# A change to a kernel

A Trainium2 kernel in Tile. Each change is traced through the code before it is run; then its result is given, and at the end why.

## The inputs

From the reference program:

~~~python
D_MODEL = 2048
BATCH = 1
SEQ = 512
DEPTH = 1
CHUNK = 64
HEAD_DIM = 128
N_HEADS_SB = 8
N_HEADS_FOX = 8
W_SB = N_HEADS_SB * HEAD_DIM
W_FOX = N_HEADS_FOX * HEAD_DIM
MIX_WIDTH = W_SB + W_FOX
IN_COLS = 3 * W_SB + 3 * W_FOX + N_HEADS_FOX
D_FF = 4 * D_MODEL
Q_BLOCK = 128
EPS = 1e-6
kernel_name = "hybrid_stickbreaking_fox_block"
_drawn_inputs = setup_inputs
def setup_inputs(seed: int = 0) -> dict:
    key = jax.random.key(seed)
    ks = jax.random.split(key, 12)
    f32 = jnp.float32
    x = jax.random.normal(ks[0], (BATCH, SEQ, D_MODEL), f32)
    g_attn = 1.0 + 0.05 * jax.random.normal(ks[1], (DEPTH, D_MODEL), f32)
    w_in = jax.random.normal(ks[2], (DEPTH, D_MODEL, IN_COLS), f32) * D_MODEL ** -0.5
    b_f = jax.random.uniform(ks[3], (DEPTH, N_HEADS_FOX), f32, 1.0, 4.0)
    g_out_sb = 1.0 + 0.05 * jax.random.normal(ks[4], (DEPTH, W_SB), f32)
    g_out_fox = 1.0 + 0.05 * jax.random.normal(ks[5], (DEPTH, W_FOX), f32)
    w_out = jax.random.normal(ks[6], (DEPTH, MIX_WIDTH, D_MODEL), f32) * MIX_WIDTH ** -0.5
    g_mlp = 1.0 + 0.05 * jax.random.normal(ks[7], (DEPTH, D_MODEL), f32)
    w_up = jax.random.normal(ks[8], (DEPTH, D_MODEL, D_FF), f32) * D_MODEL ** -0.5
    w_down = jax.random.normal(ks[9], (DEPTH, D_FF, D_MODEL), f32) * D_FF ** -0.5
    g_final = 1.0 + 0.05 * jax.random.normal(ks[10], (D_MODEL,), f32)
    return {"x": x, "g_attn": g_attn, "w_in": w_in, "b_f": b_f,
            "g_out_sb": g_out_sb, "g_out_fox": g_out_fox, "w_out": w_out,
            "g_mlp": g_mlp, "w_up": w_up, "w_down": w_down, "g_final": g_final}
def setup_inputs(seed=0):
    import zlib
    import numpy as np
    out = dict(_drawn_inputs(seed))
    spreads = {}
    factors = {}
    for name, (base, spread) in spreads.items():
        noise = np.random.default_rng([zlib.crc32(name.encode()), seed]).standard_normal(out[name].shape)
        drawn = base * np.exp(spread * noise) if base else spread * noise
        out[name] = __import__('jax').numpy.asarray(drawn.astype(out[name].dtype))
    for name, factor in factors.items():
        out[name] = (out[name] * factor).astype(out[name].dtype)
    return out
~~~

## The kernel

This version passes the check below. Parts that the changes do not touch are left out, as marked.

~~~python
from contextlib import ExitStack
import concourse.bass as bass
import concourse.tile as tile
from concourse import mybir
from concourse._compat import with_exitstack
from concourse.masks import make_identity
F32 = mybir.dt.float32
F32R = mybir.dt.float32r
AF = mybir.ActivationFunctionType
ALU = mybir.AluOpType
PSUM = bass.MemoryType.PSUM
P = 128
NT = 512
TB = NT // P
D = 2048
KC = D // P
NH = 8
DFF = 4 * D
EPS = 1e-6
SCALE = P ** -0.5
NEG = -1.0e30
WSB = NH * P
O1 = 6 * WSB
NU = DFF // P // 2
NV = 3 * P
# ... lines 26 to 28 left out
def block_kernel(ctx, tc, x, g_attn, w_in, b_f, g_out_sb, g_out_fox, w_out, g_mlp, w_up, w_down, g_final, y):
# ... lines 30 to 34 left out
    cp = ctx.enter_context(tc.tile_pool(name="const", bufs=1))
    wp = ctx.enter_context(tc.tile_pool(name="w", bufs=3))
    gates = cp.tile([P, TB, NH], F32, name="gates")
    cp.tile([P, 64], F32, name="pad0")
# ... lines 39 to 42 left out
    def split(hi, lo, src, scale=None):
        if scale is None:
            ins = act.copy(hi, src)
            lows[0] = dve.tensor_tensor(lo, src, hi.bitcast(F32), op=ALU.subtract)
        else:
            ins = act.mul(hi, src, scale)
            lows[0] = dve.scalar_tensor_tensor(lo, src, scale, hi.bitcast(F32), op0=ALU.mult, op1=ALU.subtract)
# ... lines 50 to 61 left out
    def rsqrt(out, v, a, b):
        act.activation(a, v, AF.Ln)
        act.activation(a, a, AF.Exp, scale=-0.5)
        dve.scalar_tensor_tensor(b, a, -0.5, v, op0=ALU.mult, op1=ALU.mult)
        dve.tensor_tensor(b, b, a, op=ALU.mult)
        dve.scalar_tensor_tensor(out, b, 1.5, a, op0=ALU.add, op1=ALU.mult)
    def row_rstd(ss, name):
        v = cp.tile([P, TB], F32, name=name + "v")
        dve.tensor_reduce(v, ss, axis=mybir.AxisListType.X, op=ALU.add)
        dve.tensor_scalar(v, v, 1.0 / D, EPS, op0=ALU.mult, op1=ALU.add)
        a = cp.tile([P, TB], F32, name=name + "a")
        b = cp.tile([P, TB], F32, name=name + "b")
        rsqrt(v, v, a, b)
        return v
    def u_tile(c):
        return tuple(up.tile([P, NT], F32R, tag=f"u{p}{c}", name=f"u{p}") for p in "hl")
    ident = cp.tile([P, P], F32, name="ident")
    make_identity(nc, ident)
    g_rows = cp.tile([KC, P], F32, name="g_rows")
    act.dma_start(g_rows, g_attn[0].rearrange("(h p) -> h p", p=P))
    act.preload_act_table_set("natural_log_exp_and_others")
    g_in = cp.tile([P, KC], F32, name="g_in")
    g_rest = cp.tile([P, KC + 2 * NH], F32, name="g_rest")
    g_up, g_sb, g_fx = g_rest[:, :KC], g_rest[:, KC:KC + NH], g_rest[:, KC + NH:]
    bf = cp.tile([P, NH], F32, name="bf")
    eps = cp.tile([P, 1], F32, name="eps")
    pool.memset(eps, EPS)
    cp.tile([P, 8], F32, name="pad1")
    sums = cp.tile([P, TB, 4], F32, name="ss1")
    ss1, last_sum, before_last = sums[:, :, :2], sums[:, 0, 2:3], sums[:, 1, 2:3]
    ss2 = cp.tile([P, TB, 4], F32, name="ss2")
    ss3 = cp.tile([P, TB, 4], F32, name="ss3")
# ... lines 94 to 102 left out
    h4 = [[form1.tile([P, 4, NT], F32R, tag=EARLY[2 * i + j], name=f"h{c}{i}") for j, c in enumerate("HL")] for i in range(KC // 4)]
    hH, hL = ([h4[k // 4][c][:, k % 4, :] for k in range(KC)] for c in range(2))
# ... lines 105 to 107 left out
    K8 = KC // 2
    def v_columns(h):
        return 2 * WSB + h * P if h < NH else o0 + 2 * WSB + (h - NH) * P
    class Plan:
        def __init__(self):
            self.jobs = []
        def at(self, t, f, *args):
            self.jobs.append((t, len(self.jobs), f, args))
        def run(self):
            for _, _, f, args in sorted(self.jobs, key=lambda j: j[:2]):
                f(*args)
    class Piece:
        def __init__(self, src, a, b):
            self.src, self.a, self.b = src, a, b
        def load(self):
            self.raw = wp.tile([P, self.a, self.b], F32, tag="wraw", name="wraw")
            sp.dma_start(self.raw, self.src)
        def source(self):
            return self.raw
        def cast(self):
            self.hi, self.lo = (w.rearrange("p (a b) -> p a b", a=self.a) for w in hi_lo(self.a * self.b))
            act.copy(self.hi, self.source())
        def low(self):
            lows[0] = dve.tensor_tensor(self.lo, self.source(), self.hi.bitcast(F32), op=ALU.subtract)
        def plan(self, plan, load, cast, low):
            plan.at(load, self.load)
            plan.at(cast, self.cast)
            plan.at(low, self.low)
            return self
    def q_piece(i, which, half):
        h = order[i]
        c0 = (o0 if h >= NH else 0) + h % NH * P + which * WSB
        return Piece(w_in[half * K8 * P:(half + 1) * K8 * P, c0:c0 + P].rearrange("(a p) c -> p a c", p=P), K8, P)
# ... lines 141 to 143 left out
    with ExitStack() as stage:
# ... lines 145 to 148 left out
        HALVES = slice(0, 4), slice(4, 8)
        x1 = vf.tile([P, 2, K8, 2 * P], F32, tag="e0", name="x1")
        x11, x21 = x1[:, 0], x1[:, 1]
        x12, f5 = (vf.tile([P, K8, 2 * P], F32, tag=f"e{i}", name=name) for i, name in ((1, "x12"), (2, "f5")))
        def bank(c):
            return vps["xyz".index(c)].tile([P, 2, NT], F32, tag=c, name=f"v{c}")
        def vtile(i):
            return vq[min(i, 1)].tile([P, K8, NV], F32, tag=f"q{i}", name=f"q{i}")
        def stored(i):
            return vq[0].tile([P, 2, NV], F32, tag=f"s{i}", name=f"s{i}")
# ... lines 159 to 162 left out
        plan = Plan()
# ... lines 164 to 166 left out
        def load_x(k, n):
# ... lines 168 to 174 left out
        def turn_x(k):
# ... lines 176 to 178 left out
        def x_high(k):
            act.mul(hH[k], turned[k], g_in[:, k:k + 1])
        def x_low(k):
            dve.scalar_tensor_tensor(hL[k], turned[k], g_in[:, k:k + 1], hH[k].bitcast(F32), op0=ALU.mult, op1=ALU.subtract)
        def x_more(k):
            act.mul(x1[:, :, k, :], turned[k].rearrange("p (s n) -> p s n", s=2), g_in[:, k:k + 1])
        def x_sum(k):
            g, a = g_in[:, k:k + 1], k - K8
            dve.scalar_tensor_tensor(f5[:, a, :], turned[k][:, 2 * P:], g, x21[:, a, :], op0=ALU.mult, op1=ALU.add)
            dve.tensor_scalar(x12[:, a, :], turned[k][:, :2 * P], g, None, op0=ALU.mult)
        def square_x(half, t):
            x_ = xt[half][:, :, t, :]
            act.activation(x_, x_, AF.Square, accum_out=ss1[:, t, half:half + 1])
        Y, Z = bank("y"), bank("z")
        first_ps = [Y[:, 0], Y[:, 1], Z[:, 0], Z[:, 1]]
# ... lines 194 to 228 stand in the diff
            s, j = int(name[0]) - 1, int(name[1]) - 1
            c0 = v_columns(order[2 if group == 1 else 8]) + j * NV
            for a in range(0, K8, 2):
                sp.dma_start(t_[:, a:a + 2], vrows[s][:, a:a + 2, c0:c0 + NV])
        plan.at(mm_at[6], load_quadrant, 1, "21", 0)
        TV = mm_at[KC - 1] + step - 0.2
        rows_ = xr.tile([KC + 2 * NH, P], F32, name="rows")
        def load_rows():
            i = 0
            for r in (g[0].rearrange("(h p) -> h p", p=P) for g in (g_mlp, g_out_sb, g_out_fox)):
                act.dma_start(rows_[i:i + r.shape[0], :], r)
                i += r.shape[0]
            act.dma_start(bf, b_f.to_broadcast([P, NH]))
# ... lines 242 to 256 stand in the diff
            if i == 0:
                first_v[0] = wp.tile([P, TB, 2 * P], F32, tag="wraw", name="v0")
            act.copy(first_v[0][:, 2 * i:2 * i + 2], ps[:, :, :2 * P])
# ... lines 260 to 267 stand in the diff
                self.a, self.b, self.first = 2, NV, first
                self.names = {1: ("11",), 2: ("21",), 3: ("22",), 5: ("11", "12", "11"), 6: ("11", "22", "11"),
                              4: ("21", "21", "11"), 7: ("12", "22", "12")}[p]
            def source(self):
                return quads[self.group][self.names[0]][:, self.a0:self.a0 + 2]
            def sum(self):
                out, u, v = (quads[self.group][n][:, self.a0:self.a0 + 4] for n in self.names)
                dve.tensor_tensor(out, u, v, op=ALU.subtract)
            def left(self, k):
                p = self.p
                if p in (1, 2, 4):
                    i, j = {1: (0, 0), 2: (1, 0), 4: (1, 1)}[p]
                    return [h[k + i * K8][:, j * 2 * P:(j + 1) * 2 * P] for h in (hH, hL)]
                return [h[:, k, :] for h in S[p]]
            def multiply(self):
                ps = self.T[0]
                for t in range(2):
                    ts = slice(t * P, (t + 1) * P)
                    for i in range(2):
                        k = self.a0 + i
                        lh, ll = self.left(k)
                        mm3(ps[:, t, :NV], lh[:, ts], ll[:, ts], self.hi[:, i, :], self.lo[:, i, :],
                            self.first and k == 0, k == K8 - 1)
# ... lines 291 to 297 stand in the diff
                w = Product(p, group, a, T, new is not None)
# ... lines 299 to 306 stand in the diff
        def last_sum_of_x(a):
            f = wp.tile([P, 4, 2 * P], F32, tag="wraw", name="f3")
            dve.tensor_tensor(f, x12[:, a], x11[:, a], op=ALU.subtract)
            f3.append(f)
        def form_tiles(p):
            if p == 3:
                t_ = vf.tile([P, 2, K8, 2 * P], F32R, tag="e0", name="s3")
                S[p] = [t_[:, 0], t_[:, 1]]
            else:
                S[p] = [vf.tile([P, K8, 2 * P], F32R, tag=f"e{i}", name=f"s{p}") for i in PLACES[p]]
        def form_source(p, i):
            return f3[i] if p == 3 else {5: f5, 6: x11, 7: x21}[p][:, HALVES[i]]
        def form_high(p, i):
            if i == 0:
                form_tiles(p)
# ... lines 322 to 331 stand in the diff
            for i in range(2):
                act.mul(out[:, i, :], T[0][:, i, :NV], r1s[0][:, t0 + i:t0 + i + 1])
        def added(name, T, t0, group, j):
            out = keep[name]
            for i in range(2):
# ... lines 337 to 349 stand in the diff
            xr_cm.__exit__(None, None, None)
            vq.append(stage.enter_context(tc.tile_pool(name="vq1", bufs=1, side="right", reuse_waits="tile")))
            for name, i in (("11", 1), ("12", 2), ("22", 3)):
                load_quadrant(1, name, i)
        plan.at(TV + 3.6, open_quads)
        for group in (1, 2):
# ... lines 356 to 365 stand in the diff
            plan.at(t + 4 * TP + 0.6, saved, "12", lambda: stored(0), T["y"], 0)
            product(4, group, X4, t + 4 * TP, "x")
            product(7, group, T["y"], t + 5 * TP)
            plan.at(t + 6 * TP + 0.5, added, "22", T["y"], 2, group, 1)
            plan.at(t + 6 * TP + 0.5, saved, "21", third, T["y"], 2)
            plan.at(t + 6 * TP + 1.9, added, "21", X4, 2, group, 0)
# ... lines 372 to 381 stand in the diff
                plan.at(t + 7 * TP - 1.0, load_quadrant, 2, "22", 3)
        first_piece.plan(plan, TV + 13 * TP, TV + 14 * TP - 3.5, TV + 14 * TP - 1.5)
        plan.run()
# ... lines 385 to 387 left out
    class acc:
        @staticmethod
        def tile(*args, **kwargs):
            acc_turn[0] += 1
            return accs[1 - acc_turn[0] % 2].tile(*args, **kwargs)
# ... lines 393 to 397 left out
    with tc.tile_pool(name="att", bufs=1, side="right", reuse_waits="tile") as at, \
            tc.tile_pool(name="attp", bufs=1, space=PSUM, reuse_waits="tile") as atp:
# ... lines 400 to 408 left out
        r1, fl = r1s[0], gates
        u_of, v_of, ps_of, now = {}, {}, {}, {}
        plan = Plan()
# ... lines 412 to 416 left out
        def widen_r1():
            w = now["rw"] = at.tile([P, NT], F32, tag="uh4", name="rw")
            for t in range(TB):
                dve.tensor_copy(w[:, t * P:(t + 1) * P], r1[:, t:t + 1].to_broadcast([P, P]))
# ... lines 421 to 424 left out
        def gates_1():
            for t in range(TB):
                dve.scalar_tensor_tensor(fl[:, t, :], fl[:, t, :], r1[:, t:t + 1], bf, op0=ALU.mult, op1=ALU.add)
            dve.tensor_copy(utri, tri)
            dve.tensor_copy(onesr, one)
        def gates_2():
            act.activation(fe, fl, AF.Abs)
            act.activation(fe, fe, AF.Exp, scale=-1.0)
            act.activation(fe, fe, AF.Ln, bias=1.0)
# ... lines 434 to 441 left out
        def gates_4():
            act.copy(cq, now["cps"][:, :, :NH])
            dve.tensor_tensor(cq, cq, now["cps"][:, :, NH:], op=ALU.add)
# ... lines 445 to 452 left out
        def project(i, which, piece, half, k0, k1):
            if half == 0 and k0 == 0:
                ps_of[i, which] = acc.tile([P, NT], F32, tag="acc", name="accq")
            for a in range(k0, k1):
                k = half * K8 + a
                mm3(ps_of[i, which], piece.hi[:, a, :], piece.lo[:, a, :], hH[k], hL[k], k == 0, k == KC - 1)
        def scale_u(i, which):
            f = now["qf"] = at.tile([P, NT], F32, tag="uh4", name="qf")
            ps = ps_of.pop((i, which))
            if which:
                dve.tensor_tensor(f, ps, rb, op=ALU.mult)
            else:
                dve.scalar_tensor_tensor(f, ps, SCALE, rb, op0=ALU.mult, op1=ALU.mult)
# ... lines 466 to 473 left out
        def load_v(n):
            group, i = [(0, 0), (1, 0), (1, 1), (1, 2), (2, 0), (2, 1), (2, 2)][n]
            now["vr"] = at.tile([P, TB, 2 * P], F32, tag="vr", name="vr")
            sp.dma_start(now["vr"], vd[group][:, :, i * 2 * P:(i + 1) * 2 * P])
        def high_v(n):
            v_of[n] = v_tiles()
            if n == 0:
                for t in range(TB):
                    act.mul(v_of[n][0][:, t], now["vr"][:, t], r1[:, t:t + 1])
            else:
                act.copy(v_of[n][0], now["vr"])
        def low_v(n):
            vh, vl = v_of[n]
            if n == 0:
                for t in range(TB):
                    dve.scalar_tensor_tensor(vl[:, t], now["vr"][:, t], r1[:, t:t + 1], vh[:, t].bitcast(F32), op0=ALU.mult, op1=ALU.subtract)
            else:
                dve.tensor_tensor(vl, now["vr"], vh.bitcast(F32), op=ALU.subtract)
# ... lines 492 to 497 left out
        class Head:
# ... lines 499 to 508 left out
            def plan_sb(self, plan, t):
# ... lines 510 to 513 left out
                def soft():
                    act.activation(self.w, self.w, AF.Exp, scale=-1.0)
                    act.activation(self.w, self.w, AF.Ln, bias=1.0)
                def maxed():
                    dve.scalar_tensor_tensor(self.w, self.s, 0.0, self.w, op0=ALU.max, op1=ALU.add)
                    causal(self.w, ALU.is_gt, 0.0)
                def scan():
                    for r in rows(self.w):
                        dve.tensor_tensor_scan(r[:, ::-1], r[:, ::-1], r[:, ::-1], 0.0, op0=ALU.add, op1=ALU.max)
                    dve.tensor_tensor(self.w, self.s, self.w, op=ALU.subtract)
                def weights():
                    act.activation(self.w, self.w, AF.Exp)
# ... lines 526 to 528 left out
            def plan_fox(self, plan, t):
                h = self.h - NH
                def load():
                    self.cb = at.tile([P, NT], F32, tag="ul5", name="cb")
                    sp.dma_start(self.cb, ckd[h:h + 1, :].to_broadcast([P, NT]))
                def start():
                    w = self.w = wide("w")
                    for i, r in enumerate(rows(self.s)):
                        dve.scalar_tensor_tensor(rows(w)[i], r, cq[:, i, h:h + 1], self.cb[:, :(i + 1) * P], op0=ALU.add, op1=ALU.add)
                    causal(w, ALU.is_ge, NEG)
                def maxed():
                    ml = at.tile([P, P], F32, tag="ml", name="ml")
                    self.mx, self.l = ml[:, :TB], ml[:, 16:16 + TB]
                    for i, r in enumerate(rows(self.w)):
                        dve.tensor_reduce(self.mx[:, i:i + 1], r, axis=mybir.AxisListType.X, op=ALU.max)
                    dve.tensor_scalar(self.mx, self.mx, -1.0, None, op0=ALU.mult)
                def soft():
                    for i, r in enumerate(rows(self.w)):
                        act.activation(r, r, AF.Exp, bias=self.mx[:, i:i + 1], accum_out=self.l[:, i:i + 1])
                def scale():
                    dve.reciprocal(self.l, self.l)
                    for i, r in enumerate(rows(self.w)):
                        dve.tensor_scalar(r, r, self.l[:, i:i + 1], None, op0=ALU.mult)
                for dt, f in ((-4.0, load), (10.85, start), (14.6, maxed), (16.8, soft), (20.1, scale)):
# ... lines 553 to 564 left out
                    both = at.tile([P, 2, 1280], F32R, tag="ws", name="p_last")
# ... lines 566 to 569 left out
            def product(self):
                v, hs = v_of[self.i // 2], slice(self.i % 2 * P, (self.i % 2 + 1) * P)
                if self.i == 2 * NH - 1:
                    oq = atp.tile([P, 1536], F32, tag="s", name="oq")
                    self.o, self.q = oq[:, :NT], oq[:, NT:2 * NT]
                else:
                    self.o, self.q = atp.tile([P, NT], F32, tag="o", name="o"), None
                for j in range(TB):
                    n = NT - j * P
                    js = slice(OFF_T[j], OFF_T[j] + n)
                    last_heads[0] = mm3(self.o[:, j * P:], v[0][:, j, hs], v[1][:, j, hs], self.ph[:, js], self.pl[:, js], j == 0, j == TB - 1)
# ... lines 581 to 603 left out
            def norm_1(self):
                act.activation(self.ra, self.q, AF.Ln, scale=1.0 / P, bias=eps)
                act.activation(self.ra, self.ra, AF.Exp, scale=-0.5)
            def norm_2(self):
                gv = g_sb[:, self.h:self.h + 1] if self.h < NH else g_fx[:, self.h - NH:self.h - NH + 1]
                sq, va, ra = self.sq, self.va, self.ra
                dve.scalar_tensor_tensor(sq, self.q, P * EPS, ra, op0=ALU.add, op1=ALU.mult)
                dve.tensor_tensor(sq, sq, ra, op=ALU.mult)
                dve.scalar_tensor_tensor(va, sq, -3.0 * P, ra, op0=ALU.add, op1=ALU.mult)
                dve.scalar_tensor_tensor(mixed[:, self.h, :], self.os, gv, va, op0=ALU.mult, op1=ALU.mult)
        class WeightSums:
            def __init__(self, m, ds, place):
                self.m, self.ds, self.place, self.n = m, ds, place, len(ds) * NT
            def load(self, sides=(0, 1)):
                if 0 in sides:
                    self.b = self.place()
                    self.q = [self.b[:, i] for i in range(4)]
                for s in sides:
                    src = w_out[(2 * self.m + s) * P:(2 * self.m + s + 1) * P].rearrange("p (j c) -> p j c", j=2)
                    sp.dma_start(self.b[:, 2 * s:2 * s + 2], src[:, :, self.ds[0] * NT:self.ds[0] * NT + self.n])
            def high(self, i):
                self.both = at.tile([P, 2, NT], F32R, tag="thi", name="tboth")
                act.copy(self.both[:, 0], self.q[(0, 2)[i]][:, :NT])
            def low(self, i):
                dve.tensor_tensor(self.both[:, 1], self.q[(0, 2)[i]][:, :NT], self.both[:, 0].bitcast(F32), op=ALU.subtract)
                sp.dma_start(wraws[i][:, self.m // 2, :, self.m % 2], self.both.bitcast(F32))
            def sum(self, i):
                out, u, v = ((0, 1, 0), (1, 3, 1), (3, 3, 0), (2, 2, 3))[i]
                dve.tensor_tensor(self.q[out], self.q[u], self.q[v], op=ALU.subtract)
            def high_6(self):
                self.hi = at.tile([P, 2, NT], F32R, tag="thi", name="thi")[:, 0]
                act.copy(self.hi, self.q[3][:, :NT])
            def low_6(self):
                t2 = self.q[3][:, :NT]
                dve.tensor_tensor(t2.bitcast(F32R), t2, self.hi.bitcast(F32), op=ALU.subtract)
                sp.dma_start(whigh[:, self.m // 2, self.m % 2], self.hi.bitcast(F32))
            def store(self, q0=0, q1=4):
                sp.dma_start(wsums[:, self.m // 2, q0:q1, self.ds[0]:self.ds[0] + len(self.ds), self.m % 2],
# ... lines 642 to 662 stand in the diff
            if step == 0 and t == 0:
                banks = [accs[1].tile([P, NT], F32, tag="acc", name="accv") for _ in range(2)]
                now["v"] = [banks[t_ // 2][:, t_ % 2 * 2 * P:(t_ % 2 + 1) * 2 * P] for t_ in range(TB)]
            ts = slice(t * P, (t + 1) * P)
            for i in range(4):
                k = 4 * step + i
                mm3(now["v"][t], hH[k][:, ts], hL[k][:, ts], pieces[step].hi[:, i, :], pieces[step].lo[:, i, :],
                    k == 0 and t % 2 == 0, k == KC - 1)
        def take_last_values():
            vh, vl = v_of[NH - 1] = v_tiles()
            for t in range(TB):
                split(vh[:, t, :], vl[:, t, :], now["v"][t], r1[:, t:t + 1])
            last_heads[2] = lows[0]
        TRI, TPER = 0.681, 27.05
        heads = [Head(i) for i in range(2 * NH)]
        T0 = 0.0
        begin_ = [T0 - 21.8] + [T0 + 0.0 + TPER * n for n in range(2 * NH)]
        for n in range(2 * NH + 1):
            t = TPER * n
            i_s, i_o = n - 1, n - 2
            if n < 2 * NH:
                pieces = []
                for a, (which, hf) in enumerate(((0, 0), (0, 1), (1, 0), (1, 1))):
                    if n + a == 0:
                        pieces.append(first_piece)
                        continue
                    cast, low = ((-11.7, -6.9), (0.3, 5.4), (5.6, 10.9), (12.45, 13.95))[a]
                    if n == 1 and a == 0:
                        cast, low = -7.0, -5.0
                    if n == 0:
                        cast, low = ((0, 0), (0.3, 1.5), (3.0, 5.0), (10.9, 13.0))[a]
                    pieces.append(q_piece(n, which, hf).plan(plan, t + cast - 16, t + cast, t + low))
# ... lines 695 to 697 left out
                for a, k0, k1, dt in marks:
                    plan.at(t + dt, project, n, (0, 0, 1, 1)[a], pieces[a], a % 2, k0, k1)
                for which, dt in ((0, 21.4), (1, TPER + 0.3)):
# ... lines 701 to 703 left out
            else:
                pieces = []
                for a in range(4):
                    c = v_columns(order[2 * NH - 2])
                    k0 = 4 * a
                    w = Piece(w_in[k0 * P:(k0 + 4) * P, c:c + 2 * P].rearrange("(a p) c -> p a c", p=P), 4, 2 * P)
                    cast, low = ((-11.7, -6.9), (0.3, 3.3), (9.0, 10.0), (13.0, 14.5))[a]
                    pieces.append(w.plan(plan, t + cast - 16, t + cast, t + low))
                unit = 0
                for a in range(4):
                    for tt in range(TB):
                        dt = 1.45 * unit + (0 if unit < 2 else 1.95) + (0 if unit < 13 else 1.1)
                        plan.at(t + dt, last_values, pieces, a, tt)
# ... lines 717 to 719 left out
            if 0 <= i_s < 2 * NH:
                H = heads[i_s]
                ts = t + 6.45 if n < 2 * NH else t + 2.95
                plan.at(ts, H.scores)
                (H.plan_sb if H.h < NH else H.plan_fox)(plan, ts - 6.45)
                tp = t + 23.3 if n < 2 * NH else t + 2.9 + 1.95 + 1.45 * 11 - 0.05
                plan.at(tp, H.turn)
                plan.at(tp + 1.2, H.p_high)
# ... lines 728 to 736 stand in the diff
                plan.at(t + 2.7, H.square)
                plan.at(t + 4.6, H.square_low)
                plan.at(t + 6.0, H.norm_sums)
                plan.at(t + 6.55, H.norm_1)
                plan.at(t + 7.95, H.norm_2)
        for i, dt in ((2 * NH - 2, 1.0), (2 * NH - 1, 3.0)):
            H = heads[i]
            plan.at(t_end + dt, H.product)
            plan.at(t_end + dt + 2.0, H.square)
            plan.at(t_end + dt + 3.7, H.square_low)
            plan.at(t_end + dt + 4.5, H.norm_sums)
            plan.at(t_end + dt + 5.0, H.norm_1)
            plan.at(t_end + dt + 6.3, H.norm_2)
        for dt, f in ((5.4, widen_r1), (6.0, turn_r1), (6.7, lambda: act.copy(rb, now["rb"])), (6.8, gates_1), (8.0, gates_2), (10.8, gates_3),
# ... lines 751 to 759 stand in the diff
    for cm in acc_cms[::-1]:
        cm.__exit__(None, None, None)
    form2 = ctx.enter_context(tc.tile_pool(name="form2", bufs=1, reuse_waits="tile"))
    class form:
        @staticmethod
        def tile(*args, tag, **kwargs):
            return (form1 if tag in EARLY else form2).tile(*args, tag=tag, **kwargs)
    G_ORDER = (1, 2, 6, 5, 7, 3, 4)
    G = {p: [form.tile([P, NH, 2 * P], F32R, tag=ROOMS[2 * i + c], name=f"g{p}") for c in range(2)]
         for i, p in enumerate(G_ORDER)}
# ... lines 770 to 782 left out
    def a_source(p, c, s=None):
        a11, a21, a12, a22 = (c[:, :, i, j:j + 2 * P] for i in range(2) for j in (0, 2 * P))
        s = a22 if s is None else s
        if p == 5:
            dve.tensor_tensor(s, a21, a22, op=ALU.add)
# ... lines 788 to 796 left out
    class Unit:
        def __init__(self, u):
# ... lines 799 to 803 left out
            if u >= 2:
                self.load(0)
                self.load(1)
            self.A = None
            self.both = u >= 2
        def load(self, i, a=slice(0, KC // 2)):
            if a.start == 0:
                self.raw = rw.tile([P, KC // 2, 2 * P], F32, tag="rw", name="wu")
                self.b.append([self.raw[:, :, j * P:(j + 1) * P] for j in range(2)])
            sp.dma_start(self.raw[:, a], self.rows[i][:, a])
# ... lines 814 to 851 left out
        def product(self, p):
            ins = self.multiply(p, self.parts(p))
            self.finish(p)
            return ins
        def copies(self, p):
# ... lines 857 to 867 left out
            at_ = {6: (1, t1), 2: (0, t1), 7: (1, t2), 4: (0, t2)}.get(p)
            if at_ is not None:
                ps = self.B if p == 2 else self.A
                act.copy(self.c[:, at_[0], at_[1]], ps[:, :2 * P])
                act.copy(self.m6 if p == 6 else self.l[:, at_[0], at_[1]], ps[:, 2 * P:])
        def sums(self, p):
            t1, t2 = slice(0, 2 * P), slice(2 * P, NT)
            if p == 7:
                for q, ps in ((self.c, self.C[:, :2 * P]), (self.l, self.C[:, 2 * P:])):
                    dve.tensor_tensor(q[:, 1, t2], q[:, 1, t2], ps, op=ALU.add)
            if p == 3:
                dve.tensor_tensor(self.c[:, 1, t1], self.c[:, 1, t1], self.C[:, :2 * P], op=ALU.add)
                dve.tensor_tensor(self.l[:, 1, t1], self.m6, self.C[:, 2 * P:], op=ALU.add)
                dve.tensor_tensor(self.c, self.c, self.l, op=ALU.add)
# ... lines 882 to 885 left out
        def finish(self, p):
# ... lines 887 to 906 left out
            if p == 7:
                dve.tensor_tensor(self.c[:, 1, t2], self.m, self.C, op=ALU.add)
            if p == 2:
                dve.tensor_tensor(self.c[:, 0, t1], self.m1, self.B, op=ALU.add)
            if p == 4:
                act.copy(self.c[:, 0, t2], self.A)
            if p == 3:
                dve.tensor_tensor(self.c[:, 1, t1], self.m6, self.C, op=ALU.add)
# ... lines 915 to 917 left out
    A, B, C = (q.tile([P, 2, NT], F32, name=f"acco{c}") for c, q in zip("abc", (aps, bps, cps)))
# ... lines 919 to 929 left out
    def out_piece(p, db, m0):
        hi, lo = (w.rearrange("p (a b) -> p a b", a=2) for w in hi_lo(2 * NT))
        if db == 0 and p in (1, 2):
            begun_ = [sp.dma_start(w.bitcast(F32), wraws[p - 1][:, m0 // 2, i]) for i, w in enumerate((hi, lo))][1]
        elif db == 0 and p == 6:
# ... lines 935 to 948 left out
        raw = wp.tile([P, 2, NT], F32, tag="wraw", name="wo")
# ... lines 950 to 957 left out
    first_loads = [(u, k, slice(a, a + 2)) for u in range(2) for k in range(2) for a in range(0, KC // 2, 2)]
    hr, quarter = [[None, None], [None, None]], {}
    def begin(t, j, db):
        if t + j + db == 0:
            quarter[t, j] = wp.tile([P, 2, NT], F32, tag="wraw", name="x2")
# ... lines 963 to 965 left out
    def take(p, db):
        q, ps = {1: ((0, 0), A[db]), 5: ((1, 1), C), 6: ((0, 1), A[db]), 2: ((0, 0), B[db]), 7: ((1, 1), A[db]),
                 3: ((0, 1), C), 4: ((1, 0), A[db])}[p]
        for t in range(2) if p == 4 else [slice(0, 2)]:
            dve.tensor_tensor(quarter[q][:, t, :], quarter[q][:, t, :], ps[:, t, :], op=ALU.add)
    def turn_quarter(t0, j, db):
# ... lines 972 to 986 left out
    def take_squares():
        t0, n, x_ = squares.pop(0)
# ... lines 989 to 1083 left out
        st = wp.tile([P, 2, 2, 2 * P], F32R, tag="wraw", name="st")
# ... lines 1085 to 1095 left out
        st = wp.tile([P, 2, NT], F32R, tag="wraw", name="su")
# ... lines 1097 to 1110 left out
    def load_b(group, db):
# ... lines 1112 to 1114 left out
        for s in range(2):
            for j in range(2):
                t_ = rw.tile([P, n, NT], F32, tag="rw", name="wd")
                c0 = j * 2 * NT + db * NT
# ... lines 1119 to 1158 left out
    def add_residual(p, db):
        t0, j = {2: (0, 0), 3: (0, 1), 4: (1, 0), 7: (1, 1)}[p]
        r = wp.tile([P, 2, NT], F32, tag="wraw", name="xr")
# ... lines 1162 to 1194 left out
    dve.tensor_reduce(v2, ss2, axis=mybir.AxisListType.X, op=ALU.add)
    dve.tensor_scalar(v2, v2, 1.0 / D, EPS, op0=ALU.mult, op1=ALU.add)
    ev = cp.tile([P, TB], F32, name="ev")
    dve.scalar_tensor_tensor(ev, v2, EPS, v2, op0=ALU.mult, op1=ALU.mult)
# ... lines 1199 to 1228 left out
        if w is not None and k not in srcs and k not in rooms:
# ... lines 1230 to 1232 left out
        if w is not None and k not in rooms:
# ... lines 1234 to 1237 left out
        if w is not None and k in srcs:
# ... lines 1239 to 1241 left out
    def form_low():
# ... lines 1243 to 1298 left out
    ws, us = {}, [None, None]
# ... lines 1300 to 1316 left out
    pieces = [(p, db) for db in range(2) for p in (2, 3, 7, 4)]
# ... lines 1318 to 1372 left out
    in_w = lambda shape, name: wp.tile(shape, F32R, tag="wraw", name=name)
# ... lines 1374 to 1411 left out
        v, a, b_ = (cp.tile([P, 1], F32, name=f"{c}3{t}") for c in "vab")
# ... lines 1413 to 1418 left out
        act.activation(a, a, AF.Exp, scale=-0.5)
# ... lines 1420 to 1480 left out
def kernel(**inputs):
# ... lines 1482 to 1487 left out
    arrays, args = {}, []
    for name in _INS:
        a = _np.ascontiguousarray(inputs[name])
        arrays[f"in_{name}_dram"] = a
        args.append(nc.dram_tensor(f"in_{name}_dram", a.shape, _mybir.dt.from_np(a.dtype), kind="ExternalInput").ap())
    for i, (shape, dtype) in enumerate(_OUTS):
        dt = _mybir.dt.from_np(_np.dtype(dtype))
        args.append(nc.dram_tensor(f"out_{i}_dram", shape, dt, kind="ExternalOutput").ap())
# ... lines 1496 to 1500 left out
~~~

## The check

Each version is built for the chip and then run in the instruction-level simulator with its race detector on. The run must end, and the outputs must be finite and agree with the reference within bounds. A version can fail by a data race, a semaphore race, a deadlock, NaN or inf, wrong values, a read of memory that it has not written, or a refusal by the build. The simulator fills memory that was never written with NaN and refuses most reads of bytes that still belong to an earlier tile. Tile gives a tile its slot at its first write; tiles of one tag take their slots in the order in which the code first writes them, while other ready work may be reordered; a deadlock over slots is found when the kernel is built.

## Change 1, to the kernel above

~~~diff
--- before.py
+++ after.py
@@ -194,35 +194,48 @@
         w_rows = w_in.rearrange("(s a p) c -> a p s c", s=2, p=P)
         c0, m = v_columns(order[0]), 2 * P + NH
         w_of = {}
-        def first_values(j, piece, i):
-            for t in range(TB):
+        def first_values(j, piece, i, half):
+            for t in (2 * half, 2 * half + 1):
                 ts = slice(t * P, (t + 1) * P)
                 mm3(first_ps[t][:, :m], hH[j][:, ts], hL[j][:, ts], piece.hi[:, i, :], piece.lo[:, i, :], j == 0, j == KC - 1)
         seq = [j for k in range(K8) for j in (k, k + K8)]
-        t0, step = 6.5, 1.95
+        t0, step = 6.5, 1.93
         mm_at = {j: t0 + step * n for n, j in enumerate(seq)}
         LOADS = {0: 1, 1: 1, 2: 2, 4: 4}
-        for n, j in enumerate(seq):
+        pieces = {}
+        for j in (0, K8):
+            pieces[j] = Piece(w_rows[0][:, j // K8:j // K8 + 1, c0:c0 + m], 1, m), 0
+        for k in range(1, K8):
+            w = Piece(w_rows[k][:, :, c0:c0 + m], 2, m)
+            pieces[k], pieces[k + K8] = (w, 0), (w, 1)
+        begin = [(load_x, 0, 1), (pieces[0][0].load,), (load_x, 8, 1), (pieces[8][0].load,), (load_x, 1, 1), (load_x, 9, 1),
+                 (pieces[1][0].load,), (load_x, 2, 2), (load_x, 10, 2), (pieces[2][0].load,), (pieces[3][0].load,),
+                 (load_x, 4, 4), (load_x, 12, 4)]
+        for i, (f, *args) in enumerate(begin):
+            plan.at(-50 + i, f, *args)
+        for j in seq:
             k, t = j % K8, mm_at[j]
-            if k in LOADS:
-                plan.at(-50 + k + j / KC, load_x, j, LOADS[k])
-            plan.at(t - 3.0, turn_x, j)
-            plan.at(t - 2.5, x_high, j)
-            plan.at(t - 1.7, x_low, j)
+            plan.at(t - 2.95 if j else -1.0, turn_x, j)
+            plan.at(t - 2.2, x_high, j)
+            plan.at(t - 1.45, x_low, j)
             if j < K8:
-                plan.at(t - 1.8, x_more, j)
+                plan.at(t - 1.5, x_more, j)
             else:
-                plan.at(t - 0.9, x_sum, j)
+                plan.at(t - 0.7, x_sum, j)
+            w, i = pieces[j]
             if k == 0:
-                piece = Piece(w_rows[0][:, j // K8:j // K8 + 1, c0:c0 + m], 1, m).plan(plan, -50 + k + j / KC, t - 2.2, t - 1.0)
-                plan.at(t, first_values, j, piece, 0)
+                plan.at(t - 2.1, w.cast)
+                plan.at(t - 1.3, w.low)
             elif j < K8:
-                piece = Piece(w_rows[k][:, :, c0:c0 + m], 2, m).plan(plan, -50 + k + 0.6 if k in LOADS else t - 9, t - 1.1, t - 0.95)
-                plan.at(t, first_values, j, piece, 0)
-                plan.at(t + step, first_values, j + K8, piece, 1)
+                if k > 3:
+                    plan.at(t - 13, w.load)
+                plan.at(t - 3.2, w.cast)
+                plan.at(t - 2.6, w.low)
+            for half in range(2):
+                plan.at(t + 0.74 * half, first_values, j, w, i, half)
         plan.at(-60, columns, g_in, g_rows, KC)
         for t in range(TB):
-            plan.at(mm_at[3] + 2 * step * (t + 1) + 0.3, square_x, 0, t)
+            plan.at(mm_at[4 + t] - 0.8, square_x, 0, t)
         quads = {1: {}, 2: {}}
         def load_quadrant(group, name, i):
             t_ = quads[group][name] = vtile(i)
@@ -242,15 +255,16 @@
         def take_rows():
             columns(g_rest, rows_, KC + 2 * NH)
             dve.tensor_scalar(g_rest[:, KC:], g_rest[:, KC:], -0.5 / P, None, op0=ALU.mult)
-        plan.at(mm_at[4], load_rows)
-        plan.at(TV - 0.1, take_rows)
+        plan.at(mm_at[3] - 0.8, load_rows)
+        plan.at(TV + 0.6, take_rows)
         def sums_of_x(p, a):
             out, u, v = {7: (x21, x11, x21), 6: (x11, f5, x11)}[p]
             dve.tensor_tensor(out[:, a], u[:, a], v[:, a], op=ALU.subtract)
-        plan.at(mm_at[5] + 1.0, sums_of_x, 7, HALVES[0])
-        plan.at(mm_at[6] + 1.0, sums_of_x, 6, HALVES[0])
+        plan.at(mm_at[5] - 0.7, sums_of_x, 7, HALVES[0])
+        plan.at(mm_at[6] - 0.7, sums_of_x, 6, HALVES[0])
+        plan.at(mm_at[7] - 0.6, sums_of_x, 7, HALVES[1])
         for t in range(TB):
-            plan.at(TV + 0.2 + t, square_x, 1, t)
+            plan.at(TV - 2.4 + (0, 1.8, 3.6, 5.6)[t], square_x, 1, t)
         S = {}
         first_v = [None]
         def copy_first(i, ps):
@@ -260,8 +274,8 @@
             act.copy(gates[:, 2 * i:2 * i + 2], ps[:, :, 2 * P:m])
             if i == 1:
                 sp.dma_start(vd[0], first_v[0])
-        plan.at(TV + 1.0, copy_first, 0, Y)
-        plan.at(TV + 4.0, copy_first, 1, Z)
+        plan.at(TV + 4.3, copy_first, 0, Y)
+        plan.at(TV + 6.5, copy_first, 1, Z)
         class Product(Piece):
             def __init__(self, p, group, a, T, first):
                 self.p, self.a0, self.T, self.group = p, a, T, group
@@ -291,7 +305,7 @@
         def new_bank(T, c):
             T[0] = bank(c)
         TP = 8.45
-        def product(p, group, T, t, new=None, leads=(6.9, 4.3, 2.4)):
+        def product(p, group, T, t, new=None, leads=(6.4, 4.2, 2.6)):
             if new is not None:
                 plan.at(t - 0.01, new_bank, T, new)
             for n, a in enumerate(range(0, K8, 2)):
@@ -299,8 +313,15 @@
                 tm = t + TP / 4 * n
                 if len(w.names) > 1 and a % 4 == 0:
                     plan.at(tm - leads[0], w.sum)
-                plan.at(tm - leads[1], w.cast)
-                plan.at(tm - leads[2], w.low)
+                if group == 1 and p == 2:
+                    plan.at(t + (-3.3, -1.5, 0.3, 2.3)[n], w.cast)
+                    plan.at(t + (-1.5, -0.3, 2.2, 4.0)[n], w.low)
+                elif group == 1 and p == 1:
+                    plan.at(t + (-3.35, -1.25, 0.85, 2.95)[n], w.cast)
+                    plan.at(t + (-2.45, -0.15, 1.95, 4.15)[n], w.low)
+                else:
+                    plan.at(tm - leads[1], w.cast)
+                    plan.at(tm - leads[2], w.low)
                 plan.at(tm, w.multiply)
         PLACES = {5: (3, 4), 6: (5, 6), 7: (1, 2)}
         f3 = []
@@ -322,10 +343,10 @@
             act.copy(S[p][0][:, HALVES[i]], form_source(p, i))
         def form_low(p, i):
             dve.tensor_tensor(S[p][1][:, HALVES[i]], form_source(p, i), S[p][0][:, HALVES[i]].bitcast(F32), op=ALU.subtract)
-        def make_left(p, t):
+        def make_left(p, high, low):
             for i in range(2):
-                plan.at(t + 2.0 * i, form_high, p, i)
-                plan.at(t + 2.0 * i + 1.2, form_low, p, i)
+                plan.at(TV + high[i], form_high, p, i)
+                plan.at(TV + low[i], form_low, p, i)
         keep = {}
         def saved(name, tile_, T, t0):
             out = keep[name] = tile_()
@@ -337,13 +358,24 @@
                 dve.scalar_tensor_tensor(out[:, i, :], T[0][:, i, :NV], r1s[0][:, t0 + i:t0 + i + 1], out[:, i, :], op0=ALU.mult, op1=ALU.add)
             sp.dma_start(vd[group][:, t0:t0 + 2, j * NV:(j + 1) * NV], out)
         r1s = [None]
+        r1_ab = [cp.tile([P, TB], F32, name=f"r1{c}") for c in "vab"]
+        def r1_begin():
+            v, a, b = r1_ab
+            dve.tensor_reduce(v, ss1, axis=mybir.AxisListType.X, op=ALU.add)
+            dve.tensor_scalar(v, v, 1.0 / D, EPS, op0=ALU.mult, op1=ALU.add)
+            act.activation(a, v, AF.Ln)
+            act.activation(a, a, AF.Exp, scale=-0.5)
         def take_r1():
-            r1s[0] = row_rstd(ss1, "r1")
-        plan.at(TV + 7.3, take_r1)
-        plan.at(TV + 9.5, sums_of_x, 6, HALVES[1])
-        plan.at(TV + 8.4, sums_of_x, 7, HALVES[1])
+            v, a, b = r1_ab
+            dve.scalar_tensor_tensor(b, a, -0.5, v, op0=ALU.mult, op1=ALU.mult)
+            dve.tensor_tensor(b, b, a, op=ALU.mult)
+            dve.scalar_tensor_tensor(v, b, 1.5, a, op0=ALU.add, op1=ALU.mult)
+            r1s[0] = v
+        plan.at(TV + 5.0, r1_begin)
+        plan.at(TV + 7.5, take_r1)
+        plan.at(TV + 1.0, sums_of_x, 6, HALVES[1])
         for i in range(2):
-            plan.at(TV + 34.0 + 1.2 * i, last_sum_of_x, HALVES[i])
+            plan.at(TV + (3.1, 25.9)[i], last_sum_of_x, HALVES[i])
         def third():
             return wp.tile([P, 2, NV], F32, tag="wraw", name="s2")
         def open_quads():
@@ -356,10 +388,10 @@
             t = TV + 7 * TP * (group - 1)
             T = {c: [None] for c in "xyz"}
             X4 = [None]
-            product(2, group, T["x"], t, "x", (6.9, 4.3, 2.4) if group == 2 else (0, 4.0, 2.2))
-            plan.at(t + TP + 0.6, saved, "11", lambda: stored(0), T["x"], 0)
-            product(1, group, T["y"], t + TP, "y", (6.9, 4.3, 2.4) if group == 2 else (0, 2.2, 1.1))
-            plan.at(t + 2 * TP + 0.6, added, "11", T["y"], 0, group, 0)
+            product(2, group, T["x"], t, "x", (6.9, 4.3, 2.4) if group == 2 else (0, 0, 0))
+            plan.at(t + TP + (5.0 if group == 1 else 0.6), saved, "11", lambda: stored(0), T["x"], 0)
+            product(1, group, T["y"], t + TP, "y")
+            plan.at(t + 2 * TP + (4.6 if group == 1 else 0.6), added, "11", T["y"], 0, group, 0)
             product(5, group, T["z"], t + 2 * TP, "z")
             plan.at(t + 3 * TP + 0.6, saved, "22", lambda: stored(1), T["z"], 2)
             product(6, group, T["y"], t + 3 * TP)
@@ -372,10 +404,10 @@
             product(3, group, T["z"], t + 6 * TP)
             plan.at(t + 7 * TP + 0.6, added, "12", T["z"], 0, group, 1)
             if group == 1:
-                make_left(5, t + 2 * TP - 6.5)
-                make_left(6, t + 3 * TP - 6.0)
-                make_left(7, t + 5 * TP - 6.0)
-                make_left(3, t + 6 * TP - 6.0)
+                make_left(5, (8.0, 10.2), (9.2, 11.8))
+                make_left(6, (12.5, 18.5), (16.2, 20.0))
+                make_left(7, (28.4, 31.5), (30.0, 33.2))
+                make_left(3, (40.0, 44.0), (42.2, 46.0))
                 plan.at(t + 5 * TP - 1.0, load_quadrant, 2, "21", 0)
                 plan.at(t + 5 * TP - 0.9, load_quadrant, 2, "11", 1)
                 plan.at(t + 6 * TP - 1.0, load_quadrant, 2, "12", 2)
@@ -642,21 +674,24 @@
                              self.b[:, q0:q1].rearrange("p q (d c) -> p q d c", c=NT))
         def whole(m, t):
             w = WeightSums(m, (0, 1), lambda: mixed[:, :NH].rearrange("p (q a) n -> p q (a n)", a=2))
-            for dt, f in ((-15.0, lambda: w.load((0,))), (2.7, lambda: w.load((1,))), (21.5, lambda: w.high(0)), (22.3, lambda: w.low(0)), (TPER + 1.75, lambda: w.high(1)),
+            for dt, f in ((-15.0 if m else 6.5, lambda: w.load((0,))), (2.7 if m else 6.6, lambda: w.load((1,))),
+                          (21.5, lambda: w.high(0)), (22.3, lambda: w.low(0)), (TPER + 1.75, lambda: w.high(1)),
                           (TPER + 2.5, lambda: w.low(1)), (TPER + 3.3, lambda: w.sum(0)), (TPER + 6.7, lambda: w.sum(1)), (TPER + 6.8, lambda: w.store(0, 2)),
-                          (TPER + 9.2, lambda: w.sum(2)), (TPER + 24.7, lambda: w.sum(3)),
+                          (TPER + 9.2, lambda: w.sum(2)), (TPER + 17.5, lambda: w.sum(3)),
                           (2 * TPER + 1.75, w.high_6), (2 * TPER + 2.5, w.low_6), (2 * TPER + 2.6, lambda: w.store(2, 4))):
                 plan.at(t + dt, f)
-        def half(m, d, t):
+        def half(m, d, n):
+            t = TPER * n
             w = WeightSums(m, (d,), lambda: at.tile([P, 2, 1280], F32, tag="ws", name="ws")
                            .rearrange("p a b -> p (a b)")[:, :4 * NT].rearrange("p (q n) -> p q n", q=4))
-            jobs = [(-12.0, w.load)]
+            jobs = [(8.3, w.load)]
             if d == 0:
-                jobs += [(1.75, lambda: w.high(0)), (2.5, lambda: w.low(0)), (3.3, lambda: w.sum(0)), (5.4, lambda: w.high(1)),
-                         (6.7, lambda: w.low(1)), (21.5, lambda: w.sum(1)), (23.6, lambda: w.sum(2)), (23.8, w.high_6),
-                         (24.4, lambda: w.sum(3)), (25.0, w.low_6), (25.1, w.store)]
+                c = 23.2 if n > 7 else 16.4
+                jobs += [(c, lambda: w.high(0)), (c + 0.7, lambda: w.low(0)), (c + 1.2, lambda: w.sum(0)), (c + 2.0, lambda: w.sum(1)),
+                         (TPER + 1.75, lambda: w.high(1)), (TPER + 2.4, lambda: w.low(1)), (TPER + 3.1, lambda: w.sum(2)), (TPER + 3.8, lambda: w.sum(3)),
+                         (TPER + 5.6, w.high_6), (TPER + 6.4, w.low_6), (TPER + 6.5, w.store)]
             else:
-                jobs += [(2.5, lambda: w.sum(0)), (3.3, lambda: w.sum(1)), (6.7, lambda: w.sum(2)), (23.6, lambda: w.sum(3)), (23.7, w.store)]
+                jobs += [(23.7, lambda: w.sum(0)), (24.4, lambda: w.sum(1)), (25.1, lambda: w.sum(2)), (TPER + 2.4, lambda: w.sum(3)), (TPER + 2.5, w.store)]
             for dt, f in jobs:
                 plan.at(t + dt, f)
         def last_values(pieces, step, t):
@@ -728,9 +763,9 @@
                 plan.at(tp + 2.5, H.p_low)
                 if i_s % 2 == 0 and i_s < 2 * NH - 2:
                     p_ = i_s // 2
-                    plan.at(t - 10.0, load_v, p_)
-                    plan.at(t + 16.5, high_v, p_)
-                    plan.at(t + 23.65, low_v, p_)
+                    plan.at(t - 12.0, load_v, p_)
+                    plan.at(t + (5.4 if i_s >= NH else 16.5), high_v, p_)
+                    plan.at(t + (6.3 if i_s >= NH else 23.65), low_v, p_)
             if 0 <= i_o < 2 * NH - 2:
                 H = heads[i_o]
                 plan.at(t + 0.68, H.product)
@@ -751,9 +786,10 @@
                       (12.0, gates_4), (13.4, gates_5), (14.0, gates_6)):
             plan.at(dt, f)
         for m in range(4):
-            whole(m, TPER * (2 * m + 1))
-        for n, (m, d) in ((9, (5, 1)), (10, (6, 0)), (11, (6, 1)), (12, (7, 0)), (13, (7, 1)), (0, (4, 0)), (1, (5, 0)), (2, (4, 1))):
-            half(m, d, TPER * n)
+            whole(m, TPER * 2 * m)
+        for m in range(4, NH):
+            half(m, 0, 2 * m - 1)
+            half(m, 1, 2 * m)
         plan.run()
     manual.__exit__(None, None, None)
     up_cm.__exit__(None, None, None)
~~~

### Trace

1. Hunks in diff order.
 - `first_values` is split into halves; `step` goes 1.95 to 1.93; `pieces` and `begin` move the loads of x and `wraw`. `turn_x`, `x_high`, `x_low`, `x_more`, `x_sum`, casts and lows get new times.
 - `load_rows`, `take_rows`, `sums_of_x`, `square_x` and `copy_first` get new times. `sums_of_x(7, HALVES[1])` moves in front of TV.
 - `product` gets new cast and low times for group 1. `make_left` takes absolute times (tags e0 to e6).
 - `row_rstd(ss1)` becomes `r1_begin` and `take_r1`. `last_sum_of_x` moves to TV+3.1 and TV+25.9 (tag `wraw`).
 - `saved` and `added` for "11" move later.
 - `whole` and `half` shift (tags `thi`, `ws`, and `mixed`). `load_v`, `high_v` and `low_v` shift.

2. Time base. `plan.run()` sorts by time, so times fix the code order. `seq` is 0,8,1,9,...,7,15. mm_at[0]=6.5, mm_at[8]=8.43, mm_at[1]=10.36, mm_at[4]=21.94, mm_at[5]=25.80, mm_at[6]=29.66, mm_at[7]=33.52, mm_at[15]=35.45. TV = 35.45+1.93-0.2 = 37.18.

3. `wraw` has 3 slots. Do the early loads block? The first writes are pieces 0, 8, 1, 2, 3. Piece 2 waits for piece 0 (cast 4.4, low 5.2). Piece 3 waits for piece 8, whose x chunk `load_x, 8, 1` is ahead of it. `load_x, 4, 4` and `load_x, 12, 4` come behind, and casts 0 and 8 do not read them. Piece 4 loads at 8.94, after piece 1's low at 7.76; piece 5 loads at 12.8, after piece 2's low at 11.62. No cycle follows from these lines. The slots behind `hi_lo` are left out.

4. Split matmuls: `for t in (2 * half, 2 * half + 1)` with half 0 and 1 covers t=0..3 once per j. The flags are `j == 0` and `j == KC - 1`. Half 0 addresses both halves of Y, half 1 both halves of Z, as in the single call. The last half runs at 35.45+0.74=36.19, and Y is copied at TV+4.3. Coverage is complete; the lines of `mm3` are left out.

5. `sums_of_x(7, a)` is x21[a] = x11[a] - x21[a], in place. Who still needs the old x21? `x_sum(k)` does: `f5[:, a, :]` = turned*g + `x21[:, a, :]`, a = k-8, so f5 is the sum x22 + x21.
 - First half: a=0..3, read by x_sum(8..11). x_sum(11) is at mm_at[11]-0.7 = 20.01-0.7 = 19.31. The in-place sum is at 25.80-0.7 = 25.10, later. Correct.
 - Second half: a=4..7, read by x_sum(12..15). x_sum(12) is at 23.87-0.7 = 23.17 and x_sum(14) at 31.59-0.7 = 30.89. The in-place sum is `plan.at(mm_at[7] - 0.6, ...)` = 32.92. x_sum(15) is at 35.45-0.7 = 34.75, which is after 32.92.
 Is x11[7] present by then? x_more(7) runs at 33.52-1.5 = 32.02, so the sum has written inputs and gives no NaN. `HALVES[1]` is slice(4, 8), so it includes a=7. At 34.75, `f5[:, 7]` becomes x22[7] + (x11[7] - x21[7]) instead of x22[7] + x21[7]. The old code ran this sum at TV+8.4, after every x_sum.

6. Is the order a real dependency rather than a race? Both instructions are DVE accesses to the same tile, and Tile tracks read-after-write in code order. The reader therefore receives the replaced value on every schedule; the result is finite.

7. Where does it go? `form_source` gives S5 = f5, and `sums_of_x(6, HALVES[1])` at TV+1.0 makes x11 = f5 - x11, the source for S6 and for f3 = x12 - x11. So S5, S6 and S3 are all wrong in chunk a=7. S7 is right. These left operands serve groups 1 and 2, the values of every head pair except the first and the last. The deviation is x11 - 2*x21 in one of eight contraction chunks, of unit size because x is normal and g near 1. That is a sizeable part of a value, far above rounding.

8. Sums of the first half: 6 at 28.96 reads f5[0:4] from x_sum up to 19.31, and x11 after sum 7 at 25.10. Correct.

9. Rooms of x. x12 (e1) is last read at TV+25.9, and S7 is written at TV+28.4. f5 (e2) is last read at TV+11.8 by form_low(5, 1). x1 (e0) is last read at TV+33.2, and S3 is written at TV+40. f3[0] holds one `wraw` slot from TV+3.1 to TV+42.2, f3[1] a second from TV+25.9 to TV+46; v0 uses the third. `third()` comes at TV+51.2. All fit.

10. r1: ss1 is last written by square_x at TV-2.4+5.6 = TV+3.2; r1_begin is at TV+5.0, take_r1 at TV+7.5, and the first use in `saved` at TV+8.45+5.0. `added` "11" is at TV+21.5, before product 6 reuses bank y at TV+25.35. The xr pool closes at TV+3.6, after square_x at 3.2 and take_rows at 0.6.

11. `ws`: half(m,0) stores at 2m*TPER+6.5 and half(m,1) loads at 2m*TPER+8.3; half(m,1) stores at (2m+1)*TPER+2.5 and the next load is at +8.3. Sums 0 and 1 leave q2 alone before high(1). Sound. `whole` reloads q0 and q1 at +39.1, after sum(2) at +36.25.

12. `thi` in `att`, bufs=1: whole(3).high_6 is at 162.3+55.85 = 218.15, and half(4,0).high(1) at 189.35+28.8 = 218.15. low(1) is at 218.80, low_6 at 218.90. If high_6 comes first, the second tile waits for low_6, which the code writes after low(1) on DVE. low_6 is itself ready and may go ahead of low(1), so no cycle is certain. A context that holds strict order would deadlock here; the lines that set up `manual` are left out. This remains possible only.

13. `high_v` at t+5.4 for later heads follows the last product with the old values at t+0.68, and its load is at t-12. Nothing is lost.

14. Weighing: step 5 is certain on every schedule and gives finite wrong values in nearly all heads. The slot interleave of step 12 would show earlier, at the build, but rests on unseen ordering rules. The forecast is that the kernel builds and ends, and the output disagrees with the reference because `x_sum(15)` reads x21 after its in-place replacement.

Verdict before the run: it gives wrong values (chance of passing: 4 in 100).

### Result

The version deadlocked.

~~~text
DeadlockException: Deadlock detected!
Tile ws_3549 (needed by I-3550, InstDMACopy from kernel.py::655) is waiting for a slot of tag 'ws' (without tag= or offset=, a tile's tag is its name) of pool 'att' (bufs=1); all of that tag's slots are held by ws_3298.
Tile wraw_3456 (needed by I-3457, InstDMACopy from kernel.py::124) is waiting for a slot of tag 'wraw' (without tag= or offset=, a tile's tag is its name) of pool 'w' (bufs=3); all of that tag's slots are held by wraw_3344, wraw_3389, wraw_3437.
Tile vr_4055 (needed by I-4056, InstDMACopy from kernel.py::509) is waiting for a slot of tag 'vr' (without tag= or offset=, a tile's tag is its name) of pool 'att' (bufs=1); all of that tag's slots are held by vr_3606.
Tile tboth_3486 (needed by I-3487, InstTensorCopy from kernel.py::658) is waiting for a slot of tag 'thi' of pool 'att' (bufs=1); all of that tag's slots are held by thi_3484.
If the tiles on a line above must be live at the same time, raise bufs= for their tag or give some of them another tag.
  line 1532, in kernel: with _tile.TileContext(nc, schedule_with_timeline_sim=True) as tc:
~~~

## Trying a fix

Step 12 names this collision: `thi_3484` is `whole(3)`'s `high_6`, and `tboth_3486` is `half(4, 0)`'s `high(1)`. Its `low(1)` at 218.80 precedes the releasing `low_6` at 218.90, so both jobs must follow `low_6`. Step 5's early replacement of x21 also needs mending.

~~~diff
--- before.py
+++ after.py
@@ -263,5 +263,5 @@
         plan.at(mm_at[5] - 0.7, sums_of_x, 7, HALVES[0])
         plan.at(mm_at[6] - 0.7, sums_of_x, 6, HALVES[0])
-        plan.at(mm_at[7] - 0.6, sums_of_x, 7, HALVES[1])
+        plan.at(mm_at[15] - 0.5, sums_of_x, 7, HALVES[1])
         for t in range(TB):
             plan.at(TV - 2.4 + (0, 1.8, 3.6, 5.6)[t], square_x, 1, t)
@@ -689,5 +689,5 @@
                 c = 23.2 if n > 7 else 16.4
                 jobs += [(c, lambda: w.high(0)), (c + 0.7, lambda: w.low(0)), (c + 1.2, lambda: w.sum(0)), (c + 2.0, lambda: w.sum(1)),
-                         (TPER + 1.75, lambda: w.high(1)), (TPER + 2.4, lambda: w.low(1)), (TPER + 3.1, lambda: w.sum(2)), (TPER + 3.8, lambda: w.sum(3)),
+                         (TPER + 2.6, lambda: w.high(1)), (TPER + 3.3, lambda: w.low(1)), (TPER + 3.1, lambda: w.sum(2)), (TPER + 3.8, lambda: w.sum(3)),
                          (TPER + 5.6, w.high_6), (TPER + 6.4, w.low_6), (TPER + 6.5, w.store)]
             else:
~~~

`high(1)` moves to 219.00 and `low(1)` to 219.70, after `low_6` at 218.90 and before `sum(3)` at 220.20 replaces q2. The next `thi` user stays at 222.00. `sums_of_x` moves to 34.95, after `x_sum(15)` at 34.75 and before the sum at 38.18. The new risk is that `high(1)` waits for the `whigh` store; the message shows later loads passing blocked ones. Left-out allocations may hide another fault, but a pass is more likely. Chance of passing: 82 in 100.

The patched version passed the check.

The build ends and the outputs agree, so no slot cycle or wrong value is left for the check; the patched version was not run on a chip. The patch cures both faults, though neither hunk ran alone. "both jobs must follow `low_6`" is too strong: both could also end before `high_6`. For m = 5 to 7, where nothing clashed, `high(1)` and `low(1)` also come 0.85 and 0.90 later, and `sums_of_x` comes 2.03 later, though still well before its old place at TV + 8.4.

## Why change 1 failed

With bufs=1, a second tile cannot be written before every reader of the first is done; for `high_6` these are the subtraction in `low_6` and the `whigh` store behind it. If one of the second tile's own readers stands ahead of one of them on an engine whose order is kept, the wait closes on itself. Here `low(1)` stands ahead of `low_6` on DVE. The lines that set up `manual` are left out, so that this order is kept is inferred from the runs. Before the change `whole(3)` ran `high_6` at 245.20, and the `half` at n=9 had d=1, which never takes `thi`.

The second fault has its own rule: an in-place sum has to follow every reader of the old value. At TV + 8.4 it did, after every `x_sum`.

On a chip. The build stops while the instructions are being ordered, so no program exists and nothing reaches a chip.

On a chip. The build stops while the instructions are being ordered, so no program exists and nothing reaches a chip.

The trace in hindsight. Step 12 found the pair, the single slot and the times, then weakened them: "low_6 is itself ready and may go ahead of low(1), so no cycle is certain". That assumed a reordering of two DVE instructions, which the deadlock does not bear out. It was right to name kept order as the case that deadlocks.

The `sp` queue need not be the cause. In the patched version the `wraw` load at 215.75 still stands ahead of the `whigh` DMA and by the times waits for a low at 221.80, behind `low(1)` on DVE, yet the build ends.

Step 14 ranked wrong values first, although a slot cycle stops the build before any value exists. Step 11 holds for the `ws` times, but a store that depends on `thi` is no release once `thi` is stuck.

Step 5 stands by the code. Its wrong values were never run, because the deadlock came first, and the patched version has the sum after `x_sum(15)`.

To carry over. When a change shifts two jobs that share a bufs=1 tag, write out the merged order of take and release: if one of the second take's own users stands ahead of any reader of the first tile on the same engine, and that engine may keep its order, treat it as a slot deadlock, and rank it before wrong values.
